# A change to a kernel

A Trainium2 kernel in raw Bass. Each change is traced through the code before it is run; then its result is given, and at the end why.

## The inputs

From the reference program:

~~~python
D_MODEL = 2048
BATCH = 1
SEQ = 256
DEPTH = 1
CHUNK = 64
RET_WIDTH = D_MODEL // 2
ATT_WIDTH = D_MODEL - RET_WIDTH
RET_HEADS = 8
ATT_HEADS = 8
RET_HEAD_DIM = RET_WIDTH // RET_HEADS
ATT_HEAD_DIM = ATT_WIDTH // ATT_HEADS
MIX_WIDTH = RET_WIDTH + ATT_WIDTH
IN_WIDTH = 4 * RET_WIDTH + 3 * ATT_WIDTH
LEFT_CHUNKS = 8
BAND = (LEFT_CHUNKS + 1) * CHUNK
REL_CLIP = 128
REL_SIZE = (CHUNK - 1) + REL_CLIP + 1
D_FF = 4 * D_MODEL
ROPE_BASE = 10000.0
EPS = 1e-6
GN_EPS = 1e-5
kernel_name = "hymba_retention_chunkattn_sqrelu_block"
_drawn_inputs = setup_inputs
def setup_inputs(seed: int = 0) -> dict:
    key = jax.random.key(seed)
    ks = jax.random.split(key, 12)
    f32 = jnp.float32
    nrm = lambda k, shape, scale: jax.random.normal(k, shape, f32) * scale
    return {
        "x": jax.random.normal(ks[0], (BATCH, SEQ, D_MODEL), f32),
        "norm1_g": 1.0 + nrm(ks[1], (DEPTH, D_MODEL), 0.05),
        "w_in": nrm(ks[2], (DEPTH, D_MODEL, IN_WIDTH), D_MODEL ** -0.5),
        "ret_norm_g": 1.0 + nrm(ks[3], (DEPTH, RET_WIDTH), 0.05),
        "q_norm_g": 1.0 + nrm(ks[4], (DEPTH, ATT_HEAD_DIM), 0.05),
        "k_norm_g": 1.0 + nrm(ks[5], (DEPTH, ATT_HEAD_DIM), 0.05),
        "rel_bias": nrm(ks[6], (DEPTH, ATT_HEADS, REL_SIZE), 0.2),
        "w_out": nrm(ks[7], (DEPTH, MIX_WIDTH, D_MODEL), MIX_WIDTH ** -0.5),
        "norm2_g": 1.0 + nrm(ks[8], (DEPTH, D_MODEL), 0.05),
        "w_ff1": nrm(ks[9], (DEPTH, D_MODEL, D_FF), D_MODEL ** -0.5),
        "w_ff2": nrm(ks[10], (DEPTH, D_FF, D_MODEL), D_FF ** -0.5),
    }
def setup_inputs(seed=0):
    import zlib
    import numpy as np
    out = dict(_drawn_inputs(seed))
    spreads = {}
    factors = {'ret_norm_g': 2.876, 'q_norm_g': 8.0, 'k_norm_g': 8.0, 'rel_bias': 3.01}
    for name, (base, spread) in spreads.items():
        noise = np.random.default_rng([zlib.crc32(name.encode()), seed]).standard_normal(out[name].shape)
        drawn = base * np.exp(spread * noise) if base else spread * noise
        out[name] = __import__('jax').numpy.asarray(drawn.astype(out[name].dtype))
    for name, factor in factors.items():
        out[name] = (out[name] * factor).astype(out[name].dtype)
    return out
~~~

## The kernel

This version passes the check below. Parts that the changes do not touch are left out, as marked.

~~~python
from contextlib import ExitStack
import numpy as np
import concourse.bass as bass
from concourse import mybir
P = 128
D_MODEL, SEQ, CHUNK = 2048, 256, 64
HEADS, HD = 8, 128
D_FF = 4 * D_MODEL
REL_CLIP = 128
EPS, GN_EPS = 1e-6, 1e-5
ROPE_BASE = 10000.0
MT = SEQ // P
KT = D_MODEL // P
N_ATT, N_RET, N = 3 * HD, 4 * HD, 512
SLAB_KT = 4
SLABS = KT // SLAB_KT
PIECES = 8
PIECE_KT = KT // PIECES
SLOTS = 4
AHEAD = 2
OUT_GROUPS = D_MODEL // N
WARM_UP = 13
FF_ROUNDS = D_FF // D_MODEL
G_OUT = 2 * HEADS
SCORE_COLS = SEQ + P
G_LAST = G_OUT + OUT_GROUPS - 2
RING = 3
RAW = 5
FORMS = 11
A11, A12, A22, S1, S2N, S3N, S4, REST = 0, 1, 2, 3, 4, 5, 6, 7
PAIRS = 4 * FF_ROUNDS
SLAB_ORDER = []
# ... lines 33 to 37 left out
SLAB_NO = {owner_step: s for s, owner_step in enumerate(SLAB_ORDER)}
MIX_ORDER = list(range(HEADS, 2 * HEADS)) + list(range(HEADS))
GV_NORM1, GV_NORM2, GV_RET, GV_Q, GV_K = 0, KT, 2 * KT, 2 * KT + HEADS, 2 * KT + HEADS + 1
GV = GV_K + 1
def hybrid_block(nc, x, x_cols, w_att, w_ret, w_out, w_up, w_down, gains, rel_windows, rope_cos, rope_sin, decay, out):
    f32, f32r = mybir.dt.float32, mybir.dt.float32r
    ALU, ACT, AX = mybir.AluOpType, mybir.ActivationFunctionType, mybir.AxisListType
    with ExitStack() as ctx:
        def sb(name, shape, dt=f32):
            return ctx.enter_context(nc.sbuf_tensor(name, shape, dt))
        def sem(name):
            return ctx.enter_context(nc.semaphore(name))
        base = (nc.sbuf_base + 31) // 32 * 32
        arena = sb("arena", [P, 204 * 256])
        def at(name, kb, shape, dt=f32):
            return nc.alloc_sbuf_tensor_at(name, shape, dt, offset=base + int(kb * 1024))
        xs = at("xs", 0, [P, MT, D_MODEL])
        hF_hi = at("hF_hi", 16, [P, FORMS, N], f32r)
        hF_lo = at("hF_lo", 38, [P, FORMS, N], f32r)
        dF_hi = at("dF_hi", 60, [P, FORMS, N], f32r)
        dF_lo = at("dF_lo", 82, [P, FORMS, N], f32r)
        w_hi = at("w_hi", 104, [P, RING * SLAB_KT * N], f32r)
        w_lo = at("w_lo", 128, [P, RING * SLAB_KT * N], f32r)
        raw = at("raw", 152, [P, RAW, SLAB_KT * N])
        hid = at("hid", 192, [P, MT, N])
        q1 = at("q1", 196, [P, N])
# ... lines 64 to 119 left out
        r_zn = at("r_zn", 99.5, [P, MT, HD])
        xc = [at("xc0", 200, [P, SLAB_KT * SEQ])[:]]
        xc += [dec[:].rearrange("p h n -> p (h n)")[:, b * SLAB_KT * SEQ:(b + 1) * SLAB_KT * SEQ] for b in range(3)]
        acc = [[ctx.enter_context(nc.psum_tensor(f"acc{p}{m}", [P, N], f32)) for m in range(MT)] for p in range(2)]
        bankA, bankB, bankC, bankD = [ctx.enter_context(nc.psum_tensor(f"bank{b}", [P, N], f32)) for b in "ABCD"]
        bH, bY, bZ, bW = acc[1][0], acc[1][1], acc[0][0], acc[0][1]
        bX, bF, bT = bankC, bankD, [bankA, bankB]
        x_in = [sem(f"x_in{c}") for c in range(OUT_GROUPS)]
        xc_in = [sem(f"xc_in{q}") for q in range(PIECES)]
        half_in = [sem(f"half_in{s}") for s in range(SLABS)]
        gains_in = sem("gains_in")
        rope_in = sem("rope_in")
        decay_in = sem("decay_in")
        xc_hi = sem("xc_hi")
        xc_lo = sem("xc_lo")
        bias_in = sem("bias_in")
        slab_in = [sem(f"slab_in{s}") for s in range(SLABS)]
        hi_done = sem("hi_done")
        lo_done = sem("lo_done")
        piece_used = sem("piece_used")
        m0_done = sem("m0_done")
# ... lines 141 to 196 left out
        half_used = sem("half_used")
        slab_hi = sem("slab_hi")
        slab_lo = sem("slab_lo")
        raw_in = [sem(f"raw_in{r}") for r in range(RAW)]
        summed = sem("summed")
# ... lines 202 to 222 left out
        def piece_cols(n):
            return PIECE_KT * n
        def piece(buffer, q, first, last):
            start = q % SLOTS * PIECE_KT * N
            return buffer[:, start + first:start + last]
        def tile_cols(m):
            return slice(m * P, (m + 1) * P)
        def kind(p):
            return "R" if p < 0 else "UUDD"[p % 4]
        def weights(p):
            if p < 0:
                return w_out, OUT_GROUPS - 2
            g, c = p // 4, 2 * (p % 2)
            return (w_up, 4 * g + c) if kind(p) == "U" else (w_down, 4 * g + c)
        def sources(p):
            order = [(p - 1, "Z1")]
            if p > 0:
                order.append((p - 1, "e"))
            if p < PAIRS:
                order.append((p, "a"))
            order.append((p - 1, "Z2"))
            if p < PAIRS:
                order += [(p, "b"), (p, "d")]
            return order + [(p - 1, "H1"), (p - 1, "H2")]
        LAST_READ = {"a": "P4", "b": "P7", "d": "P3", "e": "Q2"}
        READ_AT = {"Q1": "a", "P5": "a", "P6": "a", "P4": "a", "P7": "b", "P3": "d", "Q2": "e"}
# ... lines 249 to 259 left out
        def slab_no(p, step):
            return SLAB_NO[p, step]
        PLAN = raw_plan()
        def place(p, name):
            if p < 0:
                return 1, ("Z1", "Z2", "H1", "H2").index(name)
            first, second = (3, 2) if kind(p) == "D" else (2, 3)
            return {"a": (0, 0), "b": (1, 0), "e": (0, 1), "d": (1, 1), "Z1": (1, first), "Z2": (1, second),
                    "H1": (0, first), "H2": (0, second)}[name]
        def raw_of(s):
            p, step = SLAB_ORDER[s]
            return PLAN[p, READ_AT.get(step, step)]
        def ring(s):
            return slice((s + 2) % RING * SLAB_KT * N, ((s + 2) % RING + 1) * SLAB_KT * N)
        def up_block(u, n):
            return 8 * (u // 4) + 4 * (u % 4) + n
        def added(p):
            return 2 * OUT_GROUPS + 4 * (2 * (p // 4) + p % 4 - 2)
        def bank_read(engine, p, n):
            if kind(p) == "U":
                engine.wait_ge(relu_ok, up_block(p, n) + 1)
            elif kind(p) == "D":
                engine.wait_ge(acc_read_dve, added(p) + n + 1)
            else:
                engine.wait_ge(acc_read_dve, 2 * (OUT_GROUPS - 2) + n + 1)
        X_FORMS = {"Q1": 1, "P5": 3, "P6": 6, "P7": 6, "P3": 7, "Z1": 9, "Z2": 11}
        D_FORMS = {"Q1": 3, "P5": 4, "P6": 5, "P7": 6, "P3": 7, "Z1": 9, "Z2": 11}
        block = ctx.enter_context(nc.Block())
        @block.sync
        def _(sp):
            def load_slab(g, s, src, n):
                if not isinstance(g, int) or g > 0:
                    sp.wait_ge(lo_done, 8 * g - 8 + 2 * s + 2)
                sp.dma_start(raw[:, s, 0:SLAB_KT * n], src).then_inc(slab_in[s], 16)
            def load_group(g, table, index, n):
                for s in range(SLABS):
                    load_slab(g, s, table[bass.ds(index * (SLABS * P) + s * P, P), :], n)
            half_x, half_w = PIECE_KT * SEQ, PIECE_KT * N_ATT
            x_pieces = x_cols.rearrange("p k t -> p (k t)")
            for q in range(PIECES):
                s, o = q // 2, q % 2
                sp.dma_start(xc[s][:, o * half_x:(o + 1) * half_x],
                             x_pieces[:, q * half_x:(q + 1) * half_x]).then_inc(xc_in[q], 16)
                sp.dma_start(raw[:, s, o * half_w:(o + 1) * half_w],
                             w_att[s * P:(s + 1) * P, o * half_w:(o + 1) * half_w]).then_inc(
                                 slab_in[s] if o else half_in[s], 16)
                if q == 0:
                    sp.dma_start(gv[:], gains).then_inc(gains_in, 16)
            x_rows = x.rearrange("b (m p) d -> p (b m) d", p=P)
            for c in range(OUT_GROUPS):
                sp.dma_start(xs[:, :, c * N:(c + 1) * N], x_rows[:, :, c * N:(c + 1) * N]).then_inc(x_in[c], 16)
                if c == 0:
                    load_slab(1, 0, w_ret[0:P, :], N_RET)
            load_slab(1, 1, w_ret[P:2 * P, :], N_RET)
            load_slab(1, 2, w_ret[2 * P:3 * P, :], N_RET)
            sp.dma_start(bias[:], rel_windows).then_inc(bias_in, 16)
            load_slab(1, 3, w_ret[3 * P:4 * P, :], N_RET)
            sp.dma_start(cosb[:], rope_cos.rearrange("(m p) d -> p m d", p=P)).then_inc(rope_in, 16)
            sp.dma_start(sinb[:], rope_sin.rearrange("(m p) d -> p m d", p=P)).then_inc(rope_in, 16)
            sp.wait_ge(xc_lo, KT // 2)
            sp.dma_start(dec[:], decay).then_inc(decay_in, 16)
            with sp.Fori(1, HEADS) as h:
                load_group(2 * h, w_att, h, N_ATT)
                load_group(2 * h + 1, w_ret, h, N_RET)
            for c in range(OUT_GROUPS - 1):
                load_group(G_OUT + c, w_out, c, N)
            for p in range(PAIRS + 1):
                for owner, name in sources(p):
                    table, first = weights(owner)
                    c, k = place(owner, name)
                    r, _, (after, pieces) = PLAN[owner, name]
                    if pieces:
                        sp.wait_ge(lo_done, 8 * G_LAST + pieces)
                    elif after >= 0:
                        sp.wait_ge(slab_lo, after + 1)
                    row = ((first + c) * SLABS + k) * P
                    sp.dma_start(raw[:, r, :], table[row:row + P, :]).then_inc(raw_in[r], 16)
            out_rows = out.rearrange("b (m p) d -> p (b m) d", p=P)
            for p in (PAIRS - 2, PAIRS - 1):
                for n in range(4):
                    c, m = 2 * (p % 2) + (n < 2), n % 2
                    sp.wait_ge(acc_read_dve, added(p) + n + 1)
                    sp.dma_start(out_rows[:, m, c * N:(c + 1) * N], xs[:, m, c * N:(c + 1) * N]).then_inc(stored, 16)
            sp.wait_ge(stored, 4 * MT * 16)
        @block.gpsimd
        def _(pool):
            nc.gpsimd.memset(neg_half[:], -0.5).then_inc(half_ok, 1)
            nc.gpsimd.memset(ident[:], 0.0).then_inc(zeroed, 1)
            pool.wait_ge(zeroed, 1)
            nc.gpsimd.affine_select(out=ident[:], in_=ident[:], compare_op=ALU.not_equal, fill=1.0, base=0,
                                    pattern=[[-1, P]], channel_multiplier=1).then_inc(ident_ok, 1)
            pool.wait_ge(half_ok, 1)
            pool.wait_ge(me_ok, 1)
            nc.gpsimd.tensor_tensor(rstd1[:], me[:], neg_half[:, 0:MT], ALU.pow).then_inc(rstd1_ok, 1)
            pool.wait_ge(bias_in, 16)
            nc.gpsimd.memset(bias[0:CHUNK, :, P + CHUNK:2 * P], -1e30).then_inc(mask_ok, 1)
            def att_power(h):
                pool.wait_ge(a_ms_ok, h + 1)
                nc.gpsimd.tensor_tensor(a_rs[:], a_ms[:], neg_half[:], ALU.pow).then_inc(a_rs_ok, 1)
            def ret_power(h):
                pool.wait_ge(r_ve_ok, h + 1)
                nc.gpsimd.tensor_tensor(r_rs[:], r_ve[:], neg_half[:, 0:MT], ALU.pow).then_inc(r_rs_ok, 1)
            with pool.Fori(0, HEADS) as h:
                att_power(h)
                ret_power(h)
            def add_slabs(p):
                table, first = weights(p)
                pool.wait_ge(summed, 2 * p + 1)
                row = ((first + 1) * SLABS + 1) * P
                nc.gpsimd.dma_start(raw[:, PLAN[p, "b"][0], :], table[row:row + P, :],
                                    accum_op=ALU.add).then_inc(b_summed, 16)
                pool.wait_ge(slab_lo, slab_no(p, "P6") + 1)
                row = (first * SLABS + 1) * P
                nc.gpsimd.dma_start(raw[:, PLAN[p, "a"][0], :], table[row:row + P, :],
                                    accum_op=ALU.add).then_inc(e_summed, 16)
            add_slabs(0)
            pool.wait_ge(me2_ok, 1)
            nc.gpsimd.tensor_tensor(rstd2[:], me2[:], neg_half[:, 0:MT], ALU.pow).then_inc(rstd2_ok, 1)
            for p in range(1, PAIRS):
                add_slabs(p)
        @block.tensor
        def _(pe):
            def group(g, par, hi, lo, order, n, acc_free, work):
                for j in range(PIECES):
                    pe.wait_ge(lo_done, 8 * g + j + 1)
                    for m in range(MT):
                        if j == 0:
                            acc_free(m)
                        for t in range(PIECE_KT):
                            k = order[PIECE_KT * j + t]
                            first, last = (j == 0 and t == 0), (j == PIECES - 1 and t == PIECE_KT - 1)
                            wh = piece(w_hi, j, t * n, (t + 1) * n)
                            wl = piece(w_lo, j, t * n, (t + 1) * n)
                            o = acc[par][m][:, 0:n]
                            nc.tensor.matmul(o, hi[:, k, tile_cols(m)], wh, start=first, stop=False)
                            nc.tensor.matmul(o, hi[:, k, tile_cols(m)], wl, start=False, stop=False)
                            mm = nc.tensor.matmul(o, lo[:, k, tile_cols(m)], wh, start=False, stop=last)
                        if j == PIECES - 1 and m == 0:
                            mm.then_inc(m0_done, 1)
                    mm.then_inc(piece_used, 1)
                    for f in work.get(j, ()):
                        f()
            def free_by_act(groups):
                return lambda m: pe.wait_ge(acc_read_act, 2 * groups + m + 1)
            def free_by_dve(groups):
                return lambda m: pe.wait_ge(acc_read_dve, 2 * groups + m + 1)
            def unused(m):
                pass
            def att_T(h):
                pe.wait_ge(a_qk_ok, h + 1)
                for m in range(MT):
                    nc.tensor.transpose(bankA[:, tile_cols(m)], a_qk[:, m, 0:HD], ident[:])
                for m in range(MT):
                    mm = nc.tensor.transpose(bankB[:, tile_cols(m)], a_qk[:, m, HD:2 * HD], ident[:])
                mm.then_inc(a_T, 1)
            def att_scores(h):
                pe.wait_ge(a_qT_ok, h + 1)
                pe.wait_ge(a_kT_ok, h + 1)
                nc.tensor.matmul(bankC[:, 0:P], a_qT[:, 0:P], a_kT[:, 0:P], start=True, stop=True)
                nc.tensor.matmul(bankC[:, P:P + SEQ], a_qT[:, P:SEQ], a_kT[:, 0:SEQ],
                                 start=True, stop=True).then_inc(a_scores, 1)
            def att_PT(h):
                pe.wait_ge(a_p_ok, h + 1)
                for b in range(3):
                    mm = nc.tensor.transpose(bankD[:, b * P:(b + 1) * P], a_p[:, b * P:(b + 1) * P], ident[:])
                mm.then_inc(a_PT, 1)
            def att_pv(h):
                pe.wait_ge(a_pT_ok, h + 1)
                nc.tensor.matmul(bankC[:, 0:SEQ], ap_[:, 0, 2 * HD:3 * HD], a_pT[:, 0:SEQ], start=True, stop=False)
                nc.tensor.matmul(bankC[:, P:SEQ], ap_[:, 1, 2 * HD:3 * HD], a_pT[:, SEQ:SEQ + P],
                                 start=False, stop=True).then_inc(a_pv, 1)
            def ret_T(h):
                pe.wait_ge(r_qk_ok, h + 1)
                for m in range(MT):
                    nc.tensor.transpose(bankA[:, tile_cols(m)], r_qk[:, m, 0:HD], ident[:])
                for m in range(MT):
                    mm = nc.tensor.transpose(bankB[:, tile_cols(m)], r_qk[:, m, HD:2 * HD], ident[:])
                mm.then_inc(r_T, 1)
            def ret_scores(h):
                pe.wait_ge(r_qT_ok, h + 1)
                pe.wait_ge(r_kT_ok, h + 1)
                nc.tensor.matmul(bankD[:, 0:SEQ], r_kT[:, 0:P], r_qT[:, 0:SEQ], start=True, stop=True)
                nc.tensor.matmul(bankD[:, SEQ:SEQ + P], r_kT[:, P:SEQ], r_qT[:, P:SEQ],
                                 start=True, stop=True).then_inc(r_scores, 1)
            def ret_y(h):
                pe.wait_ge(r_sT_ok, h + 1)
                v = [rp[:, m, 2 * HD:3 * HD] for m in range(MT)]
                nc.tensor.matmul(bankC[:, 0:P], r_sT[:, 0:P], v[0], start=True, stop=True)
                nc.tensor.matmul(bankC[:, P:SEQ], r_sT[:, P:SEQ], v[0], start=True, stop=False)
                nc.tensor.matmul(bankC[:, P:SEQ], r_sT[:, SEQ:SEQ + P], v[1], start=False, stop=True).then_inc(r_y, 1)
            def ret_ZT(h):
                pe.wait_ge(r_zn_ok, h + 1)
                for m in range(MT):
                    mm = nc.tensor.transpose(bankA[:, tile_cols(m)], r_zn[:, m, :], ident[:])
                mm.then_inc(r_ZT, 1)
            def att_work(h):
                return {4: [lambda: att_T(h)], 5: [lambda: att_scores(h)], 7: [lambda: att_PT(h)]}
            def ret_work(h):
                return {0: [lambda: att_pv(h)], 3: [lambda: ret_T(h)], 4: [lambda: ret_scores(h)],
                        5: [lambda: ret_y(h)], 7: [lambda: ret_ZT(h)]}
            in_order = list(range(KT))
            pe.wait_ge(ident_ok, 1)
            for _ in range(WARM_UP):
                nc.tensor.matmul(bankD[:, 0:P], ident[:], ident[:], start=True, stop=True)
            group(0, 0, hT_hi, hT_lo, in_order, N_ATT, unused, {})
            group(1, 1, hT_hi, hT_lo, in_order, N_RET, unused, att_work(0))
            group(2, 0, hT_hi, hT_lo, in_order, N_ATT, free_by_act(0), ret_work(0))
            with pe.Fori(1, HEADS - 1) as i:
                group(2 * i + 1, 1, hT_hi, hT_lo, in_order, N_RET, free_by_act(2 * i - 1), att_work(i))
                group(2 * i + 2, 0, hT_hi, hT_lo, in_order, N_ATT, free_by_act(2 * i), ret_work(i))
            group(G_OUT - 1, 1, hT_hi, hT_lo, in_order, N_RET, free_by_act(G_OUT - 3), att_work(HEADS - 1))
            work = ret_work(HEADS - 1)
            work = {0: work[0], 1: work[3], 2: work[4], 3: work[5],
                    5: work[7] + [lambda: pe.wait_ge(r_mix_lo, HEADS - 1)],
                    6: [lambda: pe.wait_ge(r_mix_lo, HEADS)]}
            work[1] = work[1] + [lambda: pe.wait_ge(a_mix_lo, HEADS)]
            def x_blocks(c):
                pe.wait_ge(acc_read_dve, 2 * (c + 1))
                for m in range(MT):
                    n = 2 * c + m
                    if n >= 2:
                        pe.wait_ge(x_stage, n - 1)
                    for t in range(SLAB_KT):
                        mm = nc.tensor.transpose(bT[m][:, tile_cols(t)], xs[:, m, c * N + t * P:c * N + (t + 1) * P],
                                                 ident[:])
                    mm.then_inc(x_tr, 1)
            for c in range(OUT_GROUPS - 1):
                free = [free_by_act(G_OUT - 2), free_by_act(G_OUT - 1), free_by_dve(0)][c]
                group(G_OUT + c, c % 2, zT_hi, zT_lo, MIX_ORDER, N, free,
                      work if c == 0 else {1: [lambda: x_blocks(c - 1)]})
            def product(p, step, form, bank, first=False):
                hi, lo = (hF_hi, hF_lo) if kind(p) == "U" else (dF_hi, dF_lo)
                if step in X_FORMS and kind(p) == "U":
                    pe.wait_ge(hF_lo_ok, X_FORMS[step])
                elif step in D_FORMS and kind(p) == "D":
                    pe.wait_ge(dF_lo_ok, FORMS * (p // 4) + D_FORMS[step])
                s = slab_no(p, step)
                pe.wait_ge(slab_lo, s + 1)
                wh, wl = w_hi[:, ring(s)], w_lo[:, ring(s)]
                for t in range(SLAB_KT):
                    cols = slice(t * N, (t + 1) * N)
                    nc.tensor.matmul(bank[:], hi[:, form, tile_cols(t)], wh[:, cols], start=first and t == 0, stop=False,
                                     skip_group_check=True)
                    nc.tensor.matmul(bank[:], hi[:, form, tile_cols(t)], wl[:, cols], start=False, stop=False,
                                     skip_group_check=True)
                    mm = nc.tensor.matmul(bank[:], lo[:, form, tile_cols(t)], wh[:, cols], start=False,
                                          stop=t == SLAB_KT - 1, skip_group_check=True)
                mm.then_inc(slab_used, 1)
            def rest(p, step, banks, closes=False, between=None):
                hi, lo = (hF_hi, hF_lo) if kind(p) == "U" else (dF_hi, dF_lo)
                if step in X_FORMS and kind(p) == "U":
                    pe.wait_ge(hF_lo_ok, X_FORMS[step])
                elif step in D_FORMS and kind(p) == "D":
                    pe.wait_ge(dF_lo_ok, FORMS * (p // 4) + D_FORMS[step])
                form = REST + (0 if place(p, step)[1] == 2 else MT)
                s = slab_no(p, step)
                pe.wait_ge(slab_lo, s + 1)
                wh, wl = w_hi[:, ring(s)], w_lo[:, ring(s)]
                for m in range(MT):
                    if step == "Z1" and m == 1:
                        pe.wait_ge(w_seed, p + 1)
                    for t in range(SLAB_KT):
                        cols = slice(t * N, (t + 1) * N)
                        nc.tensor.matmul(banks[m][:], hi[:, form + m, tile_cols(t)], wh[:, cols], start=False, stop=False,
                                         skip_group_check=True)
                        nc.tensor.matmul(banks[m][:], hi[:, form + m, tile_cols(t)], wl[:, cols], start=False, stop=False,
                                         skip_group_check=True)
                        mm = nc.tensor.matmul(banks[m][:], lo[:, form + m, tile_cols(t)], wh[:, cols], start=False,
                                              stop=t == SLAB_KT - 1, skip_group_check=True)
                    if m == 0 and closes:
                        mm.then_inc(half_used, 1)
                    if m == 0 and between:
                        between()
                mm.then_inc(slab_used, 1)
            def rest_out(step, j):
                s = slab_no(-1, step)
                pe.wait_ge(slab_lo, s + 1)
                wh, wl = w_hi[:, ring(s)], w_lo[:, ring(s)]
                for m in range(MT):
                    if j == 0:
                        pe.wait_ge(acc_read_dve, 2 * (OUT_GROUPS - 3) + m + 1)
                    bank = (bH, bY)[m]
                    for t in range(SLAB_KT):
                        k = MIX_ORDER[SLAB_KT * j + t]
                        cols = slice(t * N, (t + 1) * N)
                        nc.tensor.matmul(bank[:], zT_hi[:, k, tile_cols(m)], wh[:, cols], start=j == 0 and t == 0, stop=False,
                                         skip_group_check=True)
                        nc.tensor.matmul(bank[:], zT_hi[:, k, tile_cols(m)], wl[:, cols], start=False, stop=False,
                                         skip_group_check=True)
                        mm = nc.tensor.matmul(bank[:], zT_lo[:, k, tile_cols(m)], wh[:, cols], start=False,
                                              stop=t == SLAB_KT - 1, skip_group_check=True)
                    if j == SLABS - 1 and m == 0:
                        mm.then_inc(half_used, 1)
                mm.then_inc(slab_used, 1)
            def hid_blocks(u, second):
                g = u // 4
                for m in range(MT):
                    n = 4 * (u % 4) + 2 * second + m
                    pe.wait_ge(hid_ok, 8 * g + n + 1)
                    if n < 2 and g == 0:
                        pe.wait_ge(x_stage, 2 * OUT_GROUPS)
                    elif n < 2:
                        pe.wait_ge(dF_lo_ok, FORMS * g)
                    elif n < 6:
                        pe.wait_ge(d_stage, 4 * g + n - 1)
                    else:
                        pe.wait_ge(dF_lo_ok, FORMS * g + 8 + n - 6)
                    for t in range(SLAB_KT):
                        mm = nc.tensor.transpose(bT[m][:, tile_cols(t)], hid[:, m, t * P:(t + 1) * P], ident[:])
                    mm.then_inc(hid_tr, 1)
            for p in range(PAIRS + 1):
                prev, live = p - 1, p < PAIRS
                was_up = kind(prev) == "U"
                if prev < 0:
                    rest_out("Z1", 0)
                else:
                    rest(prev, "Z1", (bZ, bW), between=(lambda: hid_blocks(p - 2, 1)) if kind(p - 2) == "U" else None)
                    pe.wait_ge(h_seed, p)
                    product(prev, "Q2", A12, bH)
                if live:
                    product(p, "Q1", A11, bX, first=True)
                if prev < 0:
                    x_blocks(OUT_GROUPS - 2)
                    rest_out("Z2", 1)
                else:
                    rest(prev, "Z2", (bZ, bW), closes=True)
                    pe.wait_ge(y_seed, p)
                    product(prev, "P4", A22, bY)
                if live:
                    if p > 0:
                        pe.wait_ge(p5_ok, p)
                    product(p, "P5", S1, bF, first=True)
                if prev < 0:
                    rest_out("H1", 2)
                else:
                    rest(prev, "H1", (bH, bY))
                if live:
                    pe.wait_ge(q1_ok, p + 1)
                    product(p, "P6", S2N, bX)
                if was_up:
                    hid_blocks(prev, 0)
                if prev < 0:
                    rest_out("H2", 3)
                else:
                    rest(prev, "H2", (bH, bY), closes=True)
                if live:
                    pe.wait_ge(z_seed, p + 1)
                    product(p, "P7", S3N, bX)
                    product(p, "P3", S4, bZ)
                if prev < 0:
                    x_blocks(OUT_GROUPS - 1)
        @block.scalar
        def _(act):
            def hi_piece(g, q, n):
                if isinstance(g, int) and g == 0:
                    act.wait_ge(slab_in[q // 2] if q % 2 else half_in[q // 2], 16)
                elif q % 2 == 0:
                    act.wait_ge(slab_in[q // 2], 16 * g + 16)
                if not isinstance(g, int) or 8 * g + q >= SLOTS:
                    act.wait_ge(piece_used, 8 * g + q + 1 - SLOTS)
                nc.scalar.activation(piece(w_hi, q, 0, PIECE_KT * n),
                                     raw[:, q // 2, (q % 2) * PIECE_KT * n:(q % 2 + 1) * PIECE_KT * n],
                                     ACT.Copy).then_inc(hi_done, 1)
            def group(g, n, n_next, work):
                for j in range(PIECES):
                    if j + AHEAD < PIECES:
                        hi_piece(g, j + AHEAD, n)
                    elif n_next:
                        hi_piece(g + 1, j + AHEAD - PIECES, n_next)
                    for f in work.get(j, ()):
                        f()
            def evacuate(g, par, m, dst, func, scale):
                if m == 0:
                    act.wait_ge(m0_done, g + 1)
                else:
                    act.wait_ge(piece_used, 8 * g + 8)
                n = dst.shape[-1]
                nc.scalar.activation(dst, acc[par][m][:, 0:n], func, scale=scale).then_inc(acc_read_act, 1)
            def att_proj(h):
                act.wait_ge(rstd1_ok, 1)
                for m in range(MT):
                    evacuate(2 * h, 0, m, ap_[:, m, :], ACT.Copy, rstd1[:, m:m + 1])
            def att_squares(h):
                act.wait_ge(acc_read_act, 4 * h + 2)
                for m in range(MT):
                    for s in range(2):
                        i = 2 * m + s
                        ins = nc.scalar.activation(junk[:, i * HD:(i + 1) * HD], ap_[:, m, s * HD:(s + 1) * HD],
                                                   ACT.Square, scale=HD ** -0.5, accum_out=a_ss[:, i:i + 1])
                ins.then_inc(a_ss_ok, 1)
            def att_qT(h):
                act.wait_ge(a_T, h + 1)
                nc.scalar.activation(a_qT[:], bankA[:, 0:SEQ], ACT.Copy, scale=gq[:, 0:1]).then_inc(a_qT_ok, 1)
            def att_exp(h):
                act.wait_ge(a_nmx_ok, h + 1)
                nc.scalar.activation(a_e[:, 0:P], a_s[:, 0:P], ACT.Exp, bias=a_nmx[:, 0:1], accum_out=a_sum[:, 0:1])
                nc.scalar.activation(a_e[:, P:P + SEQ], a_s[:, P:P + SEQ], ACT.Exp, bias=a_nmx[:, 1:2],
                                     accum_out=a_sum[:, 1:2]).then_inc(a_exp_ok, 1)
            def att_pT(h):
                act.wait_ge(a_PT, h + 1)
                nc.scalar.activation(a_pT[:], bankD[:, 0:SCORE_COLS], ACT.Copy).then_inc(a_pT_ok, 1)
            def att_mix(h):
                act.wait_ge(a_pv, h + 1)
                nc.scalar.activation(zT_hi[:, HEADS + h, :], bankC[:, 0:SEQ], ACT.Copy).then_inc(a_mix_hi, 1)
            def ret_proj(h):
                for m in range(MT):
                    evacuate(2 * h + 1, 1, m, rp[:, m, :], ACT.Copy, rstd1[:, m:m + 1])
            def ret_exp(h):
                act.wait_ge(acc_read_act, 4 * h + 4)
                nc.scalar.activation(r_eg[:], rp[:, :, 3 * HD:4 * HD], ACT.Exp, scale=-1.0).then_inc(r_eg_ok, 1)
            def ret_qT(h):
                act.wait_ge(r_T, h + 1)
                nc.scalar.activation(r_qT[:], bankA[:, 0:SEQ], ACT.Copy).then_inc(r_qT_ok, 1)
            def ret_scale(h):
                act.wait_ge(r_z_ok, h + 1)
                act.wait_ge(r_rs_ok, h + 1)
                for m in range(MT):
                    ins = nc.scalar.activation(r_zn[:, m, :], r_z[:, m, :], ACT.Copy, scale=r_rs[:, m:m + 1])
                ins.then_inc(r_zn_ok, 1)
            def ret_mix(h):
                act.wait_ge(r_ZT, h + 1)
                nc.scalar.activation(zT_hi[:, h, :], bankA[:, 0:SEQ], ACT.Copy,
                                     scale=gv[:, bass.ds(h + GV_RET, 1)]).then_inc(r_mix_hi, 1)
            def att_work(h):
                return {0: [lambda: att_proj(h)], 1: [lambda: att_squares(h)], 4: [lambda: att_qT(h)],
                        6: [lambda: att_exp(h)], 7: [lambda: att_pT(h)]}
            def ret_work(h):
                return {0: [lambda: ret_proj(h), lambda: att_mix(h)], 2: [lambda: ret_exp(h)],
                        3: [lambda: ret_qT(h)], 6: [lambda: ret_scale(h)], 7: [lambda: ret_mix(h)]}
            def x_hi(e):
                act.wait_ge(xc_in[e], 16)
                for k in range(2 * e, 2 * e + 2):
                    ins = nc.scalar.activation(hT_hi[:, k, :], xc[e // 2][:, (k % SLAB_KT) * SEQ:(k % SLAB_KT + 1) * SEQ],
                                               ACT.Copy, scale=gv[:, GV_NORM1 + k:GV_NORM1 + k + 1])
                ins.then_inc(xc_hi, 1)
            act.wait_ge(half_ok, 1)
            nc.scalar.activation(a_nmx[:], neg_half[:, 0:MT], ACT.Exp)
            act.wait_ge(gains_in, 16)
            for e in range(AHEAD):
                x_hi(e)
                hi_piece(0, e, N_ATT)
            work = {j: [lambda e=j + AHEAD: x_hi(e)] for j in range(PIECES - AHEAD)}
            def squares(m, c, sums, before, spare=junk[:]):
                if before:
                    act.wait_ge(squared, before)
                nc.scalar.activation(spare, xs[:, m, c * N:(c + 1) * N], ACT.Square, scale=D_MODEL ** -0.5,
                                     accum_out=sums[:, m, c:c + 1]).then_inc(squared, 1)
            def x_squares():
                for c in range(OUT_GROUPS):
                    act.wait_ge(x_in[c], 16)
                    squares(0, c, ss, c)
            work[PIECES - 1] = [x_squares]
            group(0, N_ATT, N_RET, work)
            act.wait_ge(gq_ok, 1)
# ... lines 714 to 720 left out
            def hi_slab(s):
# ... lines 722 to 739 left out
                elif s >= RING:
                    act.wait_ge(slab_used, s - RING + 1)
                nc.scalar.activation(w_hi[:, ring(s)], raw[:, r, :], ACT.Copy).then_inc(slab_hi, 1)
            def x_hi_of(form, src):
                nc.scalar.activation(hF_hi[:, form, :], src, ACT.Copy).then_inc(hF_hi_ok, 1)
            def x_forms_first():
                act.wait_ge(x_stage, 1)
                x_hi_of(A11, sx[:, 0, :])
                act.wait_ge(x_mix, 1)
                x_hi_of(S3N, sx[:, 4, :])
            def x_forms_second():
                act.wait_ge(x_mix, 2)
                x_hi_of(S1, sx[:, 1, :])
            def x_forms_third():
                act.wait_ge(x_stage, 4)
                x_hi_of(A12, sx[:, 2, :])
                x_hi_of(A22, sx[:, 3, :])
            def x_forms_fourth():
                act.wait_ge(x_mix, 3)
                x_hi_of(S2N, sx[:, 0, :])
                act.wait_ge(x_mix, 4)
                x_hi_of(S4, sx[:, 2, :])
            def x_rest(c):
                for m in range(MT):
                    act.wait_ge(x_stage, 2 * c + m + 1)
                    x_hi_of(REST + 2 * (c - 2) + m, sx[:, 3 + m if c == 2 else m, :])
            def stream_squares(c):
                act.wait_ge(acc_read_dve, 2 * c + 2)
                for m in range(MT):
                    squares(m, c, ss2, OUT_GROUPS + MT * c + m, hid[:, 0, :])
# ... lines 770 to 782 left out
            def square(u, n):
                act.wait_ge(relu_ok, up_block(u, n) + 1)
                nc.scalar.activation(hid[:, n % 2, :], hid[:, n % 2, :], ACT.Square).then_inc(hid_ok, 1)
            def keep_q1(p):
                act.wait_ge(slab_used, slab_no(p, "Q1") + 1)
                if p > 0:
                    act.wait_ge(h_seed, p)
                nc.scalar.activation(q1[:], bX[:], ACT.Copy).then_inc(q1_ok, 1)
            def keep_p5(p):
                act.wait_ge(slab_used, slab_no(p, "P5") + 1)
                if p > 0:
                    act.wait_ge(w_seed, p)
                nc.scalar.activation(p5[:], bF[:], ACT.Copy).then_inc(p5_ok, 1)
            def seed_h(p):
                act.wait_ge(q1_ok, p + 1)
                bank_read(act, p - 1, 2)
                nc.scalar.activation(bH[:], q1[:], ACT.Copy).then_inc(h_seed, 1)
            def seed_y(p):
                act.wait_ge(slab_used, slab_no(p, "P7") + 1)
                bank_read(act, p - 1, 3)
                nc.scalar.activation(bY[:], bX[:], ACT.Copy).then_inc(y_seed, 1)
            def stage(u, n, form=None):
                act.wait_ge(hid_tr, up_block(u, n) + 1)
                if form is not None:
                    d_hi(form, bT[n % 2][:])
                nc.scalar.activation(sd[:, (2, 3, 0, 1)[n], :], bT[n % 2][:], ACT.Copy).then_inc(d_stage, 1)
            def d_hi(form, src):
                nc.scalar.activation(dF_hi[:, form, :], src, ACT.Copy).then_inc(dF_hi_ok, 1)
            def d_rest(u, n):
                act.wait_ge(hid_tr, up_block(u, n) + 1)
                d_hi(REST + (2, 3, 0, 1)[n], bT[n % 2][:])
            for p in range(PAIRS + 1):
                prev, s = p - 1, slab_no(p - 1, "Z1")
                live, was_up = p < PAIRS, kind(prev) == "U"
                held_first, held_second = p >= 2 and p % 4 == 2, p >= 2 and p % 4 == 3
                g = (p - 2) // 4
                if p == 0:
# ... lines 820 to 894 left out
        def _(dve):
            def lo_piece(g, q, n):
                dve.wait_ge(hi_done, 8 * g + q + 1)
                nc.vector.tensor_tensor(piece(w_lo, q, 0, PIECE_KT * n),
                                        raw[:, q // 2, (q % 2) * PIECE_KT * n:(q % 2 + 1) * PIECE_KT * n],
                                        piece(w_hi, q, 0, PIECE_KT * n).bitcast(f32),
                                        ALU.subtract).then_inc(lo_done, 1)
            def group(g, n, n_next, work):
                for j in range(PIECES):
                    if j + AHEAD < PIECES:
                        lo_piece(g, j + AHEAD, n)
                    elif n_next:
                        lo_piece(g + 1, j + AHEAD - PIECES, n_next)
                    for f in work.get(j, ()):
                        f()
            def att_mean_squares(h):
                dve.wait_ge(a_ss_ok, h + 1)
                nc.vector.tensor_scalar(a_ms[:], a_ss[:], EPS, None, ALU.add).then_inc(a_ms_ok, 1)
# ... lines 913 to 920 left out
            def att_kT(h):
                dve.wait_ge(a_T, h + 1)
                nc.vector.tensor_scalar(a_kT[:], bankB[:, 0:SEQ], gv[:, GV_K:GV_K + 1], None,
                                        ALU.mult).then_inc(a_kT_ok, 1)
# ... lines 925 to 935 left out
            def att_probs(h):
                dve.wait_ge(a_exp_ok, h + 1)
                nc.vector.reciprocal(a_rc[:], a_sum[:]).then_inc(a_rc_ok, 1)
                dve.wait_ge(a_rc_ok, h + 1)
                nc.vector.tensor_scalar(a_p[:, 0:P], a_e[:, 0:P], a_rc[:, 0:1], None, ALU.mult)
                nc.vector.tensor_scalar(a_p[:, P:P + SEQ], a_e[:, P:P + SEQ], a_rc[:, 1:2], None,
                                        ALU.mult).then_inc(a_p_ok, 1)
            def att_mix(h):
                dve.wait_ge(a_mix_hi, h + 1)
                nc.vector.tensor_tensor(zT_lo[:, HEADS + h, :], bankC[:, 0:SEQ],
                                        zT_hi[:, HEADS + h, :].bitcast(f32), ALU.subtract).then_inc(a_mix_lo, 1)
# ... lines 947 to 960 left out
            def ret_rotated(h):
                dve.wait_ge(r_cs_ok, h + 1)
                nc.vector.tensor_tensor(r_qk[:], r_c[:], r_s[:], ALU.add).then_inc(r_qk_ok, 1)
            def ret_kT(h):
                dve.wait_ge(r_T, h + 1)
                nc.vector.tensor_copy(r_kT[:], bankB[:, 0:SEQ]).then_inc(r_kT_ok, 1)
            def ret_sigmoid(h):
                dve.wait_ge(r_eg_ok, h + 1)
                nc.vector.tensor_scalar(r_eg1[:], r_eg[:], 1.0, None, ALU.add).then_inc(r_eg1_ok, 1)
                dve.wait_ge(r_eg1_ok, h + 1)
                nc.vector.reciprocal(r_sg[:], r_eg1[:]).then_inc(r_sg_ok, 1)
            def ret_decay(h):
                dve.wait_ge(decay_in, 16)
                dve.wait_ge(r_scores, h + 1)
                nc.vector.tensor_tensor(r_sT[:], bankD[:, 0:SCORE_COLS],
                                        dec[:, bass.ds(h, 1), :].rearrange("p a k -> p (a k)"),
                                        ALU.mult).then_inc(r_sT_ok, 1)
            def ret_norm(h):
                dve.wait_ge(r_y, h + 1)
                for m in range(MT):
                    ins = nc.vector.bn_stats(r_st[:, m, :], bankC[:, tile_cols(m)])
                ins.then_inc(r_st_ok, 1)
                dve.wait_ge(r_sg_ok, h + 1)
# ... lines 984 to 991 left out
                for m in range(MT):
                    ins = nc.vector.scalar_tensor_tensor(out=r_z[:, m, :], in0=bankC[:, tile_cols(m)],
                                                         scalar=r_mv[:, m, 0:1], in1=r_gate[:, m, :],
                                                         op0=ALU.subtract, op1=ALU.mult)
                ins.then_inc(r_z_ok, 1)
            def ret_mix(h):
                dve.wait_ge(r_mix_hi, h + 1)
                nc.vector.scalar_tensor_tensor(out=zT_lo[:, h, :], in0=bankA[:, 0:SEQ],
                                               scalar=gv[:, bass.ds(h + GV_RET, 1)],
                                               in1=zT_hi[:, h, :].bitcast(f32),
                                               op0=ALU.mult, op1=ALU.subtract).then_inc(r_mix_lo, 1)
            def att_work(h):
                return {2: [lambda: att_mean_squares(h)], 3: [lambda: att_norm(h)], 4: [lambda: att_kT(h)],
                        5: [lambda: att_bias_max(h)], 6: [lambda: att_probs(h)]}
            def ret_work(h):
                return {0: [lambda: att_mix(h)], 1: [lambda: ret_rotate(h)], 2: [lambda: ret_rotated(h)],
                        3: [lambda: ret_kT(h), lambda: ret_sigmoid(h)], 4: [lambda: ret_decay(h)],
                        5: [lambda: ret_norm(h)], 7: [lambda: ret_mix(h)]}
            def x_lo(e):
                dve.wait_ge(xc_hi, e + 1)
                for k in range(2 * e, 2 * e + 2):
                    ins = nc.vector.scalar_tensor_tensor(
                        out=hT_lo[:, k, :], in0=xc[e // 2][:, (k % SLAB_KT) * SEQ:(k % SLAB_KT + 1) * SEQ],
                        scalar=gv[:, GV_NORM1 + k:GV_NORM1 + k + 1], in1=hT_hi[:, k, :].bitcast(f32),
                        op0=ALU.mult, op1=ALU.subtract)
                ins.then_inc(xc_lo, 1)
# ... lines 1018 to 1022 left out
            def x_mean_squares():
                for c in range(OUT_GROUPS):
                    dve.wait_ge(x_in[c], 16)
                    cols = xs[:, 1, c * N:(c + 1) * N]
                    nc.vector.tensor_tensor_reduce(rp[:, c % MT, :], cols, cols, 1.0 / D_MODEL, 0.0,
                                                   ALU.mult, ALU.add, ss[:, 1, c:c + 1]).then_inc(squared_dve, 1)
                    if c:
# ... lines 1030 to 1034 left out
                nc.vector.tensor_scalar(me[:], ms[:], EPS, None, ALU.add).then_inc(me_ok, 1)
            for j in range(PIECES):
                if j + AHEAD < PIECES:
                    x_lo(j + AHEAD)
                    lo_piece(0, j + AHEAD, N_ATT)
                else:
                    lo_piece(1, j + AHEAD - PIECES, N_RET)
            x_mean_squares()
            with dve.Fori(0, HEADS - 1) as i:
# ... lines 1044 to 1048 left out
            group(G_OUT, N, N, work)
            def add_to_stream(g, par, c):
                for m in range(MT):
                    if m == 0:
                        dve.wait_ge(m0_done, g + 1)
                    else:
                        dve.wait_ge(piece_used, 8 * g + 8)
                    cols = xs[:, m, c * N:(c + 1) * N]
                    nc.vector.tensor_tensor(cols, acc[par][m][:], cols, ALU.add).then_inc(acc_read_dve, 1)
            def lo_slab(s):
                if s >= len(SLAB_ORDER):
                    return
                r = raw_of(s)[0]
                dve.wait_ge(slab_hi, s + 1)
                nc.vector.tensor_tensor(w_lo[:, ring(s)], raw[:, r, :], w_hi[:, ring(s)].bitcast(f32),
                                        ALU.subtract).then_inc(slab_lo, 1)
            def sum_slabs(p, into, other, fresh):
                r, q = PLAN[p, into][0], PLAN[p, other][0]
                for name in fresh:
                    dve.wait_ge(raw_in[PLAN[p, name][0]], PLAN[p, name][1])
                nc.vector.tensor_tensor(raw[:, r, :], raw[:, r, :], raw[:, q, :], ALU.add).then_inc(summed, 1)
            def x_stage_block(n, slot):
                c, m = n // 2, n % 2
                dve.wait_ge(x_tr, n + 1)
                gain = gv[:, GV_NORM2 + SLAB_KT * c:GV_NORM2 + SLAB_KT * (c + 1)].rearrange("p (k t) -> p k t", t=1)
                nc.vector.tensor_tensor(sx[:, slot, :].rearrange("p (k t) -> p k t", k=SLAB_KT),
                                        bT[m][:].rearrange("p (k t) -> p k t", k=SLAB_KT),
                                        gain.to_broadcast([P, SLAB_KT, P]), ALU.mult).then_inc(x_stage, 1)
            def x_lo_of(n, form, slot):
                dve.wait_ge(hF_hi_ok, n)
                nc.vector.tensor_tensor(hF_lo[:, form, :], sx[:, slot, :], hF_hi[:, form, :].bitcast(f32),
                                        ALU.subtract).then_inc(hF_lo_ok, 1)
            def x_mix_of(dst, a, b, op):
                nc.vector.tensor_tensor(sx[:, dst, :], sx[:, a, :], sx[:, b, :], op).then_inc(x_mix, 1)
            def x_forms_first():
                x_stage_block(0, 0)
                x_stage_block(1, 1)
                dve.wait_ge(x_stage, 2)
                x_mix_of(4, 0, 1, ALU.subtract)
                x_lo_of(1, A11, 0)
                x_lo_of(2, S3N, 4)
            def x_forms_second():
                x_stage_block(2, 2)
                x_stage_block(3, 3)
                dve.wait_ge(x_stage, 4)
                x_mix_of(1, 1, 3, ALU.subtract)
            def x_forms_third():
                x_lo_of(3, S1, 1)
                x_lo_of(4, A12, 2)
                x_lo_of(5, A22, 3)
            def x_forms_fourth():
                dve.wait_ge(x_mix, 2)
                x_mix_of(0, 1, 0, ALU.subtract)
                dve.wait_ge(x_mix, 3)
                x_mix_of(2, 2, 0, ALU.add)
                x_lo_of(6, S2N, 0)
                x_lo_of(7, S4, 2)
            def x_stage_rest(c):
                for m in range(MT):
                    x_stage_block(2 * c + m, 3 + m if c == 2 else m)
            def x_rest(c):
                for m in range(MT):
                    x_lo_of(8 + 2 * (c - 2) + m, REST + 2 * (c - 2) + m, 3 + m if c == 2 else m)
# ... lines 1112 to 1115 left out
            def stream_mean_squares():
                dve.wait_ge(squared, OUT_GROUPS + MT * OUT_GROUPS)
                nc.vector.tensor_reduce(ms2[:], ss2[:], AX.X, ALU.add).then_inc(ms2_ok, 1)
                dve.wait_ge(ms2_ok, 1)
                nc.vector.tensor_scalar(me2[:], ms2[:], EPS, None, ALU.add).then_inc(me2_ok, 1)
            def add_bank(p, n):
# ... lines 1122 to 1125 left out
                c = 2 * (p % 2) + (n < 2) if p >= 0 else OUT_GROUPS - 1
                cols = xs[:, n % 2, c * N:(c + 1) * N]
                nc.vector.tensor_tensor(cols, (bZ, bW, bH, bY)[n][:], cols, ALU.add).then_inc(acc_read_dve, 1)
            def seed_z(p):
                dve.wait_ge(p5_ok, p + 1)
                dve.wait_ge(slab_used, slab_no(p, "P6") + 1)
                bank_read(dve, p - 1, 0)
                nc.vector.tensor_tensor(bZ[:], p5[:], bX[:], ALU.subtract).then_inc(z_seed, 1)
            def seed_w(p):
                dve.wait_ge(y_seed, p + 1)
                bank_read(dve, p - 1, 1)
                nc.vector.tensor_tensor(bW[:], p5[:], bX[:], ALU.subtract).then_inc(w_seed, 1)
            def d_lo(g, n, form, src):
                dve.wait_ge(dF_hi_ok, FORMS * g + n)
                nc.vector.tensor_tensor(dF_lo[:, form, :], src, dF_hi[:, form, :].bitcast(f32),
                                        ALU.subtract).then_inc(dF_lo_ok, 1)
            def d_mix_of(dst, a, b, op):
                nc.vector.tensor_tensor(dst, a, b, op).then_inc(d_mix, 1)
            for p in range(PAIRS + 1):
                prev, s = p - 1, slab_no(p - 1, "Z1")
                live, was_down = p < PAIRS, kind(prev) == "D"
                held_first, held_second = p >= 2 and p % 4 == 2, p >= 2 and p % 4 == 3
                g = (p - 2) // 4
                if p == 0:
# ... lines 1150 to 1229 left out
def tables():
# ... lines 1231 to 1239 left out
    return np.concatenate([cos, cos], 1), np.concatenate([-sin, sin], 1), np.ascontiguousarray(decay, dtype=f32)
def slabs(w, order=range(KT)):
    t = w.reshape(KT, P, -1)[list(order)].reshape(SLABS, SLAB_KT, P, -1)
    return t.transpose(0, 2, 1, 3).reshape(SLABS * P, -1)
def kernel(x, norm1_g, w_in, ret_norm_g, q_norm_g, k_norm_g, rel_bias, w_out, norm2_g, w_ff1, w_ff2):
# ... lines 1245 to 1247 left out
    w = np.asarray(w_in)[0].reshape(D_MODEL, 7, HEADS, HD)
    head = lambda first, last, h: w[:, first:last, h, :].reshape(D_MODEL, -1)
    up, down = np.asarray(w_ff1)[0], np.asarray(w_ff2)[0]
    vectors = [np.asarray(v)[0].reshape(-1, P).T for v in (norm1_g, norm2_g, ret_norm_g, q_norm_g, k_norm_g)]
# ... lines 1252 to 1269 left out
    }
    nc = bacc.Bacc("TRN2", target_bir_lowering=False, num_devices=1)
    arrays = {f"in_{n}": np.ascontiguousarray(a) for n, a in arrays.items()}
    args = [nc.dram_tensor(n, a.shape, mybir.dt.from_np(a.dtype), kind="ExternalInput").ap()
            for n, a in arrays.items()]
    args.append(nc.dram_tensor("out", x.shape, mybir.dt.from_np(x.dtype), kind="ExternalOutput").ap())
# ... lines 1276 to 1278 left out
~~~

## The check

Each version is built for the chip and then run in the instruction-level simulator with its race detector on. The run must end, and the outputs must be finite and agree with the reference within bounds. A version can fail by a data race, a semaphore race, a deadlock, NaN or inf, wrong values, a read of memory that it has not written, or a refusal by the build. The simulator fills memory that was never written with NaN and refuses most reads of bytes that still belong to an earlier tile.

## Change 1, to the kernel above

~~~diff
--- before.py
+++ after.py
@@ -381,17 +381,22 @@
         def _(pe):
             def group(g, par, hi, lo, order, n, acc_free, work):
                 for j in range(PIECES):
-                    pe.wait_ge(lo_done, 8 * g + j + 1)
+                    pe.wait_ge(hi_done, 8 * g + j + 1)
                     for m in range(MT):
                         if j == 0:
                             acc_free(m)
                         for t in range(PIECE_KT):
                             k = order[PIECE_KT * j + t]
-                            first, last = (j == 0 and t == 0), (j == PIECES - 1 and t == PIECE_KT - 1)
+                            nc.tensor.matmul(acc[par][m][:, 0:n], hi[:, k, tile_cols(m)],
+                                             piece(w_hi, j, t * n, (t + 1) * n), start=j == 0 and t == 0, stop=False)
+                    pe.wait_ge(lo_done, 8 * g + j + 1)
+                    for m in range(MT):
+                        for t in range(PIECE_KT):
+                            k = order[PIECE_KT * j + t]
+                            last = j == PIECES - 1 and t == PIECE_KT - 1
                             wh = piece(w_hi, j, t * n, (t + 1) * n)
                             wl = piece(w_lo, j, t * n, (t + 1) * n)
                             o = acc[par][m][:, 0:n]
-                            nc.tensor.matmul(o, hi[:, k, tile_cols(m)], wh, start=first, stop=False)
                             nc.tensor.matmul(o, hi[:, k, tile_cols(m)], wl, start=False, stop=False)
                             mm = nc.tensor.matmul(o, lo[:, k, tile_cols(m)], wh, start=False, stop=last)
                         if j == PIECES - 1 and m == 0:
@@ -494,15 +499,18 @@
                 elif step in D_FORMS and kind(p) == "D":
                     pe.wait_ge(dF_lo_ok, FORMS * (p // 4) + D_FORMS[step])
                 s = slab_no(p, step)
-                pe.wait_ge(slab_lo, s + 1)
+                pe.wait_ge(slab_hi, s + 1)
                 wh, wl = w_hi[:, ring(s)], w_lo[:, ring(s)]
                 for t in range(SLAB_KT):
                     cols = slice(t * N, (t + 1) * N)
                     nc.tensor.matmul(bank[:], hi[:, form, tile_cols(t)], wh[:, cols], start=first and t == 0, stop=False,
                                      skip_group_check=True)
-                    nc.tensor.matmul(bank[:], hi[:, form, tile_cols(t)], wl[:, cols], start=False, stop=False,
+                    nc.tensor.matmul(bank[:], lo[:, form, tile_cols(t)], wh[:, cols], start=False, stop=False,
                                      skip_group_check=True)
-                    mm = nc.tensor.matmul(bank[:], lo[:, form, tile_cols(t)], wh[:, cols], start=False,
+                pe.wait_ge(slab_lo, s + 1)
+                for t in range(SLAB_KT):
+                    cols = slice(t * N, (t + 1) * N)
+                    mm = nc.tensor.matmul(bank[:], hi[:, form, tile_cols(t)], wl[:, cols], start=False,
                                           stop=t == SLAB_KT - 1, skip_group_check=True)
                 mm.then_inc(slab_used, 1)
             def rest(p, step, banks, closes=False, between=None):
~~~

### Trace

1. The diff has two hunks, taken here in order.
   - `group`, opening wait: changes from `lo_done` to `hi_done`, at `8 * g + j + 1`.
   - `group`, new first pass: for both `m` and both `t`, the `hi` by `w_hi` matmuls write acc[par][m]. They read `hi[:, k]` and `w_hi` slot j % 4.
   - `group`, second pass: waits on `lo_done`, then runs the `hi` by `w_lo` and `lo` by `w_hi` matmuls. `m0_done` and `piece_used` stay here.
   - `product`, opening wait: changes from `slab_lo` to `slab_hi`, at `s + 1`.
   - `product`, order: the `lo` by `w_hi` matmul moves into the first loop. The `hi` by `w_lo` matmul follows a `slab_lo` wait in a second loop, whose last matmul increments `slab_used`.

2. Is `w_hi` complete when the first pass of `group` reads it? ACT increments `hi_done` on the activation that writes the piece: `nc.scalar.activation(piece(w_hi, q, ...)).then_inc(hi_done, 1)`. For g=0, j=0 the wait is 1; for g=0, j=7 it is 8; for g=3, j=4 it is 29. Each value names the matching piece. DVE may read that piece at the same time, and here PE and DVE both reading it in SBUF do no harm.

3. Can a slot be overwritten between the two passes? Piece 4 of group 0 reuses slot 0. ACT waits `piece_used >= 1` for it, and that increment sits on the last second-pass matmul of piece 0. For g=1, q=0 the wait is 5, meaning piece 4, again the slot's previous owner. Matmuls complete in program order, so the first-pass reads have finished too. The ring closes.

4. Who orders the other operand, `hi[:, k]`? In group 0 it is `hT_hi`, which ACT writes in `x_hi(e)` for k = 2e and 2e+1, followed by `.then_inc(xc_hi, 1)`. PE has no wait on `xc_hi`, so the order must come through another semaphore.

5. The old order came through DVE. `x_lo(e)` has `dve.wait_ge(xc_hi, e + 1)`, and the DVE loop calls `x_lo(j + AHEAD)` before `lo_piece(0, j + AHEAD, N_ATT)`. So `lo_done >= 3` came after `x_lo(2)`, hence after `x_hi(2)`. It covered both `hT_hi` and `hT_lo`.

6. The new order uses ACT's `hi_done`. The prologue runs `x_hi(0)`, `hi_piece(0,0)`, `x_hi(1)`, `hi_piece(0,1)`, so for j=0 and j=1 each x step is ahead of its weight piece. Those two trips are covered.

7. From j=2 the ACT order reverses. In ACT's `group(0, ...)` at j=0 the code first calls `hi_piece(g, j + AHEAD, n)`, which is `hi_piece(0, 2)`. Only then does it run `work[0]`, which is `x_hi(2)`. The activation raising `hi_done` to 3 is therefore issued before the two activations that write `hT_hi[:, 4, :]` and `hT_hi[:, 5, :]`.

8. What does PE hold when it reaches j=2 of group 0?
   - The second pass of j=1 waited `lo_done >= 2`. That covers weight pieces 0 and 1, nothing about `x_hi(2)`.
   - The new opening wait is `hi_done >= 3`, satisfied by `hi_piece(0,2)` alone.
   - `acc_free` is called only at j=0 and is `unused` here; the work is `{}`.
   
   The next instruction is `nc.tensor.matmul(acc[0][0][:, 0:n], hi[:, 4, tile_cols(0)], ...)` on `hT_hi`. The `lo_done >= 3` wait that would cover it comes after all four first-pass matmuls.

9. Could an ACT wait or a DMA arrival close this? `x_hi(2)` waits only `xc_in[2]`, while `hi_piece(0,2)` waits only `half_in[1]`. Neither makes the x write precede the `hi_done` increment. Later trips repeat it: `hi_piece(0,3)` comes after `x_hi(2)` but before `x_hi(3)`, and at ACT j=5 `hi_piece(0,7)` comes before `x_hi(7)`. At PE j=7 `hi_done >= 8` therefore covers k up to 13, but not 14 and 15. Six trips, j=2 to 7, read `hT_hi` unordered with its writer. Depending on timing, PE could also meet bytes not yet written.

10. Groups 1 to 15 read `hT_hi` again. By then PE has passed `lo_done >= 8`, which follows all eight `x_lo`, so those reads are ordered.

11. Do the output groups have the same gap on `zT_hi`? `MIX_ORDER` begins with rows 8 to 15. Row 15 is read at j=3, after the explicit `a_mix_lo >= HEADS` in work[1]. Rows 6 and 7 are read at j=7, after `r_mix_lo >= HEADS` in work[6]. Older rows were written earlier in ACT's order, ahead of the awaited `hi_done`; `zT_lo` is read only after `lo_done`. No new gap is printed there.

12. Do the banks still hand over correctly? `acc_free(m)` precedes the first write of each bank. `start` is true only at j=0, t=0 of each bank, so each bank's bits are cleared once. `m0_done` follows the last write to acc[par][0]; afterwards PE writes only acc[par][1], another bank. These close.

13. In `product`, the early `lo[:, form]` read remains behind the `hF_lo_ok` or `dF_lo_ok` wait placed above the slab wait. For `Q2` and `P4`, which have no entry, form readiness was established by earlier steps: for an up pair `P6` waited 6, and for a down pair `P3` waited 7. `slab_hi` is raised by the activation that writes `w_hi[:, ring(s)]`, and `w_lo` is read only after `slab_lo`. Reuse after three slabs waits `slab_used`, now on the final second-loop matmul. Part of `hi_slab` is left out, but its printed increment suffices for this read.

14. Are `product` banks affected? `Q1` still opens bX with `first and t == 0`, and the seeds keep explicit waits: `h_seed` before `Q2`, `y_seed` before `P4`, `z_seed` before `P7` and `P3`. The sum is reordered but has the same three products per t, so rounding alone changes.

15. Weighing: the `product` hunk appears sound. The `group` hunk removes the only path from `x_hi(2)` to PE's read of `hT_hi[:, 4]` in group 0. That missing edge exists on every schedule; whether unwritten bytes are actually consumed depends on timing. With the race detector on, the forecast is a data race between ACT's `x_hi(2)` write and PE's first-pass matmul at j=2, ahead of any unwritten read or wrong value.

Verdict before the run: it fails with a data race (chance of passing: 3 in 100).

### Result

The version failed with a data race.

~~~text
RaceCondition: Single-core race (core 0)
READ(hT_hi_63) without proper synchronization with prior op WRITE(hT_hi_63) which is Activation instruction #9, but this READ is only synchronized with Activation instructions through #8.
Prior Instruction I-5541 : ACT Activation wait:S[xc_in2]>=16 out=[dt.float32r@hT_hi_63_set+1024:[[4096, 128], [1, 256]]] in=[dt.float32@dec_65_set:[[3072, 128], [1, 256]], 0, dt.float32@gv_set+4:[[42, 128], [1, 1]], 0] func=ActivationFunctionType.Copy 
Current Instruction I-655 :  PE Matmult wait:S[hi_done]>=3 out=[dt.float32@acc00_set:[[512, 128], [1, 384]]] in=[dt.float32r@w_hi_54_set+2048:[[6144, 128], [1, 384]], dt.float32r@hT_hi_63_set+1024:[[4096, 128], [1, 128]]] start_tensor_calc=False stop_tensor_calc=False tile_size=(128, 128) tile_position=(0, 0) 
~~~

## Trying a fix

Step 7 found this fault: ACT #9 is the k=4 half of `x_hi(2)`, writing `hT_hi` at byte 1024, while the PE matmul's `hi_done>=3` reaches only ACT #8, `hi_piece(0, 2)`. The repair gives group 0's first pass a wait on `xc_hi`.

~~~diff
--- before.py
+++ after.py
@@ -382,4 +382,6 @@
             def group(g, par, hi, lo, order, n, acc_free, work):
                 for j in range(PIECES):
+                    if isinstance(g, int) and g == 0:
+                        pe.wait_ge(xc_hi, j + 1)
                     pe.wait_ge(hi_done, 8 * g + j + 1)
                     for m in range(MT):
~~~

Trip j of group 0 reads rows 2j and 2j+1, and `x_hi(j)` raises `xc_hi` to j+1 on its second activation, so all eight trips are covered. ACT alone raises the count, and `x_hi` never waits on a later PE trip, so no cycle appears. Later groups keep their order from `lo_done >= 8`. The remaining risk is an order that the early matmuls in `product` lost through left-out lines; the printed seed and form waits make that unlikely. Chance of passing: 90 in 100.

The patched version passed the check.

The run confirms that the missing order on `hT_hi` was the fault, and the patch cures it. The patched version was not run on a chip. "At byte 1024" in the cause is false: it is element 1024, 4 × 256, since the row step of 4096 counts elements. In group 0 the patch makes each first pass wait for its own `x_hi`, which a correct order needs; the first pass still need not wait for `lo_done`. The `product` hunk was never run alone.

## Why change 1 failed

The deciding rule, from the Trainium skill's architecture overview, is that engines synchronize only through semaphores. Before the change `lo_done` protected these reads: DVE ran `x_lo(j + AHEAD)`, which waits on `xc_hi`, before `lo_piece(0, j + AHEAD, N_ATT)`. A chip could read `hT_hi` before it is written and sum wrong values; whether timing hides this was not run.

The trace in hindsight. The forecast was right. Steps 7 and 8 decided it: the first gives ACT's issue order, the second the exact wait and read that race. Recounted and holding: 8·3+4+1 = 29 in step 2, `piece_used` 5 for g=1, q=0 in step 3, and k up to 13 covered at j=7 in step 9. Step 13 rests partly on left-out lines: the order of the `dF` forms behind its "`P3` waited 7", and the first branch of `hi_slab`. In the patched version the `product` hunk, the bank order and the `zT_hi` reads raised no fault in the simulator.

To carry over. When a consumer's wait is moved from a later semaphore to an earlier one, list every operand the old wait covered, including those ordered only through another engine's own wait. For each, find a wait that still orders it, and check the producer's issue order past the prologue as well as in it: here the prologue covers trips 0 and 1, and the gap opens at trip 2.
